# A change to a kernel

A Trainium2 kernel in Tile. Each change is traced through the code before it is run; then its result is given, and at the end why.

## The inputs

From the reference program:

~~~python
D_MODEL = 1024
BATCH = 1
SEQ = 256
DEPTH = 1
HEAD_DIM = 64
GRID_W = 64
NA_HEADS = 8
NA_WIN_ROWS = 8
NA_WIN_COLS = 16
NA_QCOL_BLOCK = 16
NA_KCOL_BLOCK = NA_QCOL_BLOCK + NA_WIN_COLS
DIL_CONFIGS = ((128, 1), (512, 4), (2048, 16))
DIL_HEADS_PER_GROUP = 4
DIL_N_GROUPS = len(DIL_CONFIGS)
DIL_QBLOCK = 64
ROT_DIM = HEAD_DIM // 4
ROPE_THETA = 500000.0
NA_WIDTH = NA_HEADS * HEAD_DIM
DIL_WIDTH = DIL_N_GROUPS * DIL_HEADS_PER_GROUP * HEAD_DIM
DIL_OUT_WIDTH = DIL_HEADS_PER_GROUP * HEAD_DIM
IN_WIDTH = 3 * NA_WIDTH + 3 * DIL_WIDTH + 2 * D_MODEL
PEER_HEADS = 8
PEER_NKEYS = 128
PEER_NEXPERTS = PEER_NKEYS * PEER_NKEYS
PEER_QDIM = 256
PEER_TOPK = 16
PEER_CHUNK = 256
PLE_DIM = 256
RMS_EPS = 1e-6
CHUNK = 64
Q_BLOCK = 128
MIX_WIDTH = D_MODEL
POOL_WIDTH = MIX_WIDTH // 2
POOL_WINDOWS = (2, 4, 8, 16)
POOL_GROUPS = len(POOL_WINDOWS)
POOL_GROUP_DIM = POOL_WIDTH // POOL_GROUPS
ATTN_WIDTH = MIX_WIDTH - POOL_WIDTH
DIFF_HEAD_DIM = 64
D_FF = 2816
EPS = 1e-6
def setup_inputs(seed=0):
    out = dict(first_inputs(seed))
    for name, value in second_inputs(seed + 1).items():
        if name != "x":
            out[name + "_2"] = value
    return out
def setup_inputs(seed=0):
    import zlib
    import numpy as np
    out = dict(_drawn_inputs(seed))
    spreads = {}
    factors = {'qk_norm_na': 3.072,
     'qk_norm_dil': 3.832,
     'norm_ple': 5.058,
     'lambda_q1_2': 2.919,
     'conv_b_2': 5.147,
     'pool_scale_2': 2.752,
     'attn_norm_g_2': 3.005,
     'norm_ffn_g_2': 3.534}
    for name, (base, spread) in spreads.items():
        noise = np.random.default_rng([zlib.crc32(name.encode()), seed]).standard_normal(out[name].shape)
        drawn = base * np.exp(spread * noise) if base else spread * noise
        out[name] = jnp.asarray(drawn.astype(out[name].dtype))
    for name, factor in factors.items():
        out[name] = (out[name] * factor).astype(out[name].dtype)
    return out
~~~

## The kernel

This version passes the check below. Parts that the changes do not touch are left out, as marked.

~~~python
from contextlib import ExitStack, contextmanager
import numpy as np
import concourse.bass as bass
import concourse.tile as tile
from concourse import mybir
from concourse._compat import with_exitstack
F32 = mybir.dt.float32
F32R = mybir.dt.float32r
F16 = mybir.dt.float16
BF = mybir.dt.bfloat16
I32 = mybir.dt.int32
U32 = mybir.dt.uint32
AF = mybir.ActivationFunctionType
OP = mybir.AluOpType
AX = mybir.AxisListType
PSUM = bass.MemoryType.PSUM
P = 128
S = 256
D = 1024
KD = D // P
EPS = 1e-6
NEG = -1.0e30
NKEY = 128
TOPK = 16
NROUTE = 48
NFIRST = 112
TAIL = 2
LJ = 1
TPLE = 3
TMIX = 3
RP = 2
PA = 2
PB = 2
PC = 0
PD = 1
PE_ = 2
PF = 1
# ... lines 38 to 41 left out
DP = 1
ROWAT = 1
DSQ = ((0, 0),)
EARLY = 4
HOOK = 3
ROW2 = 2
KORDER = (0, 2, 1, 3, 4, 6, 5, 7)
WARM = 8
QSTEP = 2
USTEP = 1
STEPS = (2, 1, 2)
WIDTH = (3, 6)
MIX_ORDER = (4, 5, 6, 0, 1, 2, 3, 7)
GSCALE = 16384.0
NPAIR = 22
G_MIX, G_FFN, G_PLE, G_MIX2, G_FFN2 = 0, 8, 16, 24, 32
QK_NA, QK_DIL, P_SCALE, A_GAIN, CONV_W, CONV_B = 40, 42, 44, 48, 52, 184
N_SMALL = 228
C_ID, C_BONE, C_INVF = 0, 128, 256
N_CONST = 257
ROW = [TOPK // (r + 1) for r in range(TOPK)]
OFF = [sum(ROW[:r]) for r in range(TOPK)]
NCAND = sum(ROW)
class HL:
    def __init__(self, hi, lo):
        self.hi, self.lo = hi, lo
    def __getitem__(self, i):
        return HL(self.hi[i], self.lo[i])
class Stream:
    def __init__(self, ctx, tc, nc, units, raw_bufs=4, part_bufs=3):
        self.tc, self.nc, self.units = tc, nc, units
        self.raw_bufs, self.ahead = raw_bufs, part_bufs - 1
        self.raw_pool = ctx.enter_context(tc.tile_pool(name="wraw", bufs=raw_bufs))
        self.part_pools = [ctx.enter_context(tc.tile_pool(name="wpart", bufs=part_bufs))]
        self.raw, self.part = {}, {}
        self.product = None
        self.loaded = self.split_to = self.used = 0
    def extend(self, ctx, bufs):
        self.part_pools.append(ctx.enter_context(self.tc.tile_pool(name="wpart2", bufs=bufs)))
        self.ahead += bufs
    def pieces(self, i, w):
        return [slice(0, w)] if i else [slice(0, w // 2), slice(w // 2, w)]
    def load(self, n):
        while self.loaded < min(n, len(self.units)):
            src = self.units[self.loaded]
            w = src.shape[1]
            r = self.raw_pool.tile([P, 1024], F32, name="wr", tag="wr")
            for c in self.pieces(self.loaded, w):
                self.nc.sync.dma_start(r[:, c], src[:, c])
            self.raw[self.loaded] = (r, w)
            self.loaded += 1
    def split(self, n):
        while self.split_to < min(n, len(self.units)):
            i = self.split_to
            self.load(i + 1)
            r, w = self.raw.pop(i)
            pool = self.part_pools[i % len(self.part_pools)]
            hi = pool.tile([P, 1024], F32R, name="wh", tag="wh")
            lo = pool.tile([P, 1024], F32R, name="wl", tag="wl")
            for c in self.pieces(i, w):
                self.last = [self.nc.scalar.activation(hi[:, c], r[:, c], AF.Copy).ins,
                             self.nc.vector.tensor_tensor(lo[:, c], r[:, c], hi[:, c].bitcast(F32), op=OP.subtract).ins]
            self.part[i] = HL(hi, lo)
            self.split_to += 1
            self.load(self.split_to + self.raw_bufs)
    @contextmanager
    def first(self):
        with ExitStack() as order:
            for e in self.last + ([] if self.product is None else [self.product]):
                order.enter_context(self.tc.issue_after(e))
            yield
    def get(self, ahead=None):
        i = self.used
        self.split(i + 1 + (self.ahead if ahead is None else ahead))
        self.used += 1
        return self.part.pop(i)
class Background:
    def __init__(self, stream):
        self.stream = stream
        self.jobs = []
        self.width = 1
    def add(self, gen):
        self.jobs.append(gen)
    def step(self, n=1):
        for _ in range(n):
            done = []
            for job in self.jobs[:self.width]:
                try:
                    with self.stream.first():
                        next(job)
                except StopIteration:
                    done.append(job)
            self.jobs = [j for j in self.jobs if j not in done]
    def drain(self):
        while self.jobs:
            self.step()
class Order:
    def __init__(self, tc, nc):
        self.tc, self.nc = tc, nc
        self.engines = [e.engine for e in (nc.tensor, nc.vector, nc.scalar)]
        self.start = self.stop = None
        self.last = {}
    def edge(self, after, before):
        info = mybir.DependencyInfo(mybir.DependencyClass.NoSync, mybir.DependencyReason.DATA)
        self.tc.add_manual_dep(after, before.name, info, reason="order")
    def in_turn(self, ins):
        for i, j in zip(ins, ins[1:]):
            self.edge(j.ins, i.ins)
    def begin(self):
        self.close()
        self.start, self.last = len(self.nc.cur_bb.bb.instructions), {}
    def end(self):
        if self.start is None:
            return
        for i in self.nc.cur_bb.bb.instructions[self.start:]:
            if i.engine in self.engines:
                if i.engine in self.last:
                    self.edge(i, self.last[i.engine])
                self.last[i.engine] = i
        self.start, self.stop = None, len(self.nc.cur_bb.bb.instructions)
    def close(self):
        if self.stop is None:
            return
        for i in self.nc.cur_bb.bb.instructions[self.stop:]:
            if i.engine in self.last and i.engine in self.engines[1:]:
                self.edge(i, self.last[i.engine])
        self.stop = None
def pause(n):
    for _ in range(n):
        yield
def run(gen):
    for _ in gen:
        pass
@with_exitstack
def block_kernel(ctx, tc, nc, a, out, dbg=None):
    TT, TS, STT, ACT = nc.vector.tensor_tensor, nc.vector.tensor_scalar, nc.vector.scalar_tensor_tensor, nc.scalar.activation
    MM = nc.tensor.matmul
    def debug(name, ap):
        if dbg is not None and name in dbg:
            nc.sync.dma_start(dbg[name], ap)
    cst = ctx.enter_context(tc.tile_pool(name="cst", bufs=1))
    keep = ctx.enter_context(tc.tile_pool(name="keep", bufs=1))
    pmm = ctx.enter_context(tc.tile_pool(name="pmm", bufs=2, space=PSUM))
    ptr = ctx.enter_context(tc.tile_pool(name="ptr", bufs=2, space=PSUM))
    def even(pool, shape, name, dtype=F32, bufs=None):
        t = pool.tile([P, 512 // (4 if dtype in (F32, U32) else 2)], dtype, name=name, **({} if bufs is None else {"bufs": bufs}))
        n = int(np.prod(shape))
        v = t[:, :n]
        if len(shape) > 1:
            v = v.rearrange("p (a b) -> p a b", a=shape[0])
        return v
    x = keep.tile([P, 2, D], F32, name="x")
    def load_x(n):
        for t in range(2):
            c = slice(n * 512, (n + 1) * 512)
            nc.sync.dma_start(x[:, t, c], a["x"][t][:, c])
    ident = cst.tile([P, P], F32, name="ident")
    nc.scalar.dma_start(ident, a["con"][:, :P])
    load_x(0)
    small = cst.tile([P, N_SMALL], F32, name="small")
    nc.scalar.dma_start(small, a["small"])
    nc.scalar.preload_act_table_set("natural_log_exp_and_others")
    eps = cst.tile([P, 1], F32, name="eps")
    nc.vector.memset(eps, EPS)
    ones = cst.tile([P, P], F32, name="ones")
    nc.vector.memset(ones, 1.0)
    p = ptr.tile([P, P], F32, name="warm", tag="mm")
    for i in range(WARM):
        nc.tensor.matmul(p, lhsT=ones, rhs=ones, start=True, stop=True)
    mhalf = cst.tile([P, 2], F32, name="mhalf")
    nc.vector.memset(mhalf, -0.5)
    identb = cst.tile([P, P], BF, name="identb")
    nc.vector.tensor_copy(identb, ident)
    sums = cst.tile([P, 8], F32, name="sums")
    cst.tile([P, 32], F32, name="room")
# ... lines 217 to 234 left out
    for g in range(NPAIR):
        units += [a["w_up"][g], a["w_up"][NPAIR + g]]
        if g > 2:
            units.append(a["w_down"][g - 3])
    units += [a["w_down"][g] for g in range(NPAIR - 3, NPAIR)]
    st = Stream(ctx, tc, nc, units, raw_bufs=4, part_bufs=3)
    st.load(1)
    load_x(1)
    st.load(4)
    bg = Background(st)
    order = Order(tc, nc)
    hT = HL(keep.tile([P, KD, S], F32R, name="h_hi"), keep.tile([P, KD, S], F32R, name="h_lo"))
    def mm3(o, l, r, start, stop):
        MM(o, lhsT=l.hi, rhs=r.hi, start=start, stop=False)
        MM(o, lhsT=l.hi, rhs=r.lo, start=False, stop=False)
        st.product = MM(o, lhsT=l.lo, rhs=r.hi, start=False, stop=stop).ins
    def split(dst, src):
        ins = ACT(dst.hi, src, AF.Copy)
        TT(dst.lo, src, dst.hi.bitcast(F32), op=OP.subtract)
        return ins
    def even_odd(ap):
        return ap.rearrange("p (t n) -> p n t", t=2)
    def in_order(ap):
        return ap.rearrange("p (n t) -> p n t", t=2)
    def rms_rstd(pool, small_pool=None):
        if small_pool is not None or isinstance(pool, type):
            own = small_pool or pool
            ss, rstd = own.tile([P, 2, 2], F32, name="ss"), own.tile([P, 2], F32, name="rstd")
        else:
            ss, rstd = even(pool, (2, 2), "ss"), even(pool, (2,), "rstd")
        for n in range(2):
            for t in range(2):
                junk = pool.tile([P, 512], BF, name=f"junk{int((n, t) in DSQ)}", bufs=1)
                c = slice(n * 512, (n + 1) * 512)
                if (n, t) in DSQ:
                    STT(junk, x[:, t, c], 1.0 / D, x[:, t, c], op0=OP.mult, op1=OP.mult, accum_out=ss[:, n, t:t + 1])
                else:
                    ACT(junk, x[:, t, c], AF.Square, scale=1.0 / 32, accum_out=ss[:, n, t:t + 1])
        STT(ss[:, 0, :], ss[:, 0, :], EPS, ss[:, 1, :], op0=OP.add, op1=OP.add)
        order.end()
        nc.gpsimd.tensor_tensor(rstd, ss[:, 0, :], mhalf, op=OP.pow)
        return rstd
    class Norm:
        def __init__(self, g0, ordered=False, second=None):
            self.g0, self.ordered, self.tiles, self.second = g0, ordered, {}, second
        def transposes(self, t, n):
            for k2 in (2 * n, 2 * n + 1):
                if k2 not in self.tiles:
                    if self.second is None and k2 >= 2:
                        p = pacc.tile([P, 512], F32, name=f"acc{2 * (k2 - 2)}")
                    else:
                        p = (ptr if k2 < 2 else self.second).tile([P, 512], F32, name="tr", tag="mm")
                    self.tiles[k2] = p.rearrange("p (j s) -> p j s", j=2)
                for j in range(2):
                    k = 2 * k2 + j
                    nc.tensor.transpose(self.tiles[k2][:, j, t * P:(t + 1) * P], x[:, t, k * P:(k + 1) * P], ident)
        def evacuate(self, n, part=slice(0, 4)):
            for k in KORDER[4 * n:4 * n + 4][part]:
                g = small[:, self.g0 + k:self.g0 + k + 1]
                src, dst = self.tiles[k // 2][:, k % 2, :], hT[:, k, :]
                if self.ordered:
                    src, dst = even_odd(src), HL(in_order(dst.hi), in_order(dst.lo))
                ACT(dst.hi, src, AF.Identity, scale=g)
                STT(dst.lo, src, g, dst.hi.bitcast(F32), op0=OP.mult, op1=OP.subtract)
        def rest(self):
            self.transposes(1, 1)
            self.evacuate(1)
    def token_row(pool, rstd, ordered=False):
        dg = pool.tile([P, 2, P], F32, name="dg", bufs=1)
        for t in range(2):
            TS(dg[:, t, :], ident, rstd[:, t:t + 1], None, op0=OP.mult)
        p = ptr.tile([P, S], F32, name="row", tag="mm")
        MM(p, lhsT=ones, rhs=dg, start=True, stop=True)
        row = pool.tile([P, S], F32, name="row", bufs=1)
        if ordered:
            ACT(in_order(row), even_odd(p), AF.Copy)
        else:
            ACT(row, p, AF.Copy)
        return row
    def rescale(pool, row, dst, bufs=2):
        for k in range(0, KD, 2):
            r = pool.tile([P, 2, S], F32, name="rsc", bufs=bufs)
            TT(r, hT.hi[:, k:k + 2, :].bitcast(F32), hT.lo[:, k:k + 2, :].bitcast(F32), op=OP.add)
            TT(r, r, row[:, None, :].to_broadcast([P, 2, S]), op=OP.mult)
            split(dst[:, k:k + 2, :], r)
            yield
    def feature_unit(o, w, rhs, half=None):
        for i, k in enumerate(KORDER):
            if i == HOOK and half is not None:
                half()
            mm3(o, w[:, k * P:(k + 1) * P], rhs[:, k, :], i == 0, i == KD - 1)
    def new_acc():
        return [pacc.tile([P, 512], F32, name=f"acc{i}") for i in range(4)]
    def token_unit(acc, w, lhs, k, first, last):
        for t in range(2):
            for n in range(2):
                mm3(acc[2 * t + n], lhs[:, k, t * P:(t + 1) * P], w[:, n * 512:(n + 1) * 512], first, last)
    def finish(acc, lhs_k, add, norm=None, tokens_first=False):
        if norm is not None:
            order.begin()
        ws = [st.get(len(lhs_k) - 1 - i) for i in range(len(lhs_k))]
        quarters = [(t, n) for t in range(2) for n in range(2)] if tokens_first else [(t, n) for n in range(2) for t in range(2)]
        for b, (t, n) in enumerate(quarters):
            for i, w in enumerate(ws):
                l, k = lhs_k[i]
                mm3(acc[2 * t + n], l[:, k, t * P:(t + 1) * P], w[:, n * 512:(n + 1) * 512], False, i == len(ws) - 1)
            add(t, n)
            if len(st.part_pools) > 1:
                st.split(st.used + max(1, b))
            elif b in (1, 3):
                st.split(st.used + b // 2 + 1)
            if norm is not None and b:
                if b == 3:
                    norm.evacuate(0, slice(EARLY, 4))
                norm.transposes(*quarters[b - 1])
                if b == 2:
                    norm.evacuate(0, slice(0, EARLY))
    def token_stage(acc, lhs, ks, add, norm, then={}, tail=None):
        tail = tail or TAIL
        for i, k in enumerate(ks[:-tail]):
            token_unit(acc, st.get(0 if i in then and not i else None), lhs, k, i == 0, False)
            if i in then:
                then[i]()
        finish(acc, [(lhs, k) for k in ks[-tail:]], add, norm)
    def add_to_x(acc):
        def add(t, n):
            c = slice(n * 512, (n + 1) * 512)
            TT(x[:, t, c], x[:, t, c], acc[2 * t + n], op=OP.add)
        return add
    with ExitStack() as ph:
        big = ph.enter_context(tc.tile_pool(name="b1", bufs=1))
        norm = Norm(G_MIX, second=ptr)
        for n in range(2):
            for t in range(2):
                if (t, n) != (1, 1):
                    norm.transposes(t, n)
            if n == 0:
                norm.evacuate(0)
        bones = big.tile([P, P], F32R, name="bones")
        rot = big.tile([P, 2, S], F32, name="rot")
        nc.sync.dma_start(rot, a["rot"])
        mask = big.tile([P, 2, 512], BF, name="mask")
        with tc.tile_pool(name="mraw", bufs=1) as nr:
            mraw = nr.tile([P, 1024], F32, name="mraw")
            nc.sync.dma_start(mraw, a["dil_mask"])
            nc.vector.tensor_copy(mask.rearrange("p a b -> p (a b)"), mraw)
            raw = nr.tile([P, P], F32, name="bones_raw")
            nc.sync.dma_start(raw, a["con"][:, C_BONE:C_BONE + P])
            ACT(bones, raw, AF.Copy)
        tiny = ph.enter_context(tc.tile_pool(name="t1", bufs=2))
        tiny.tile([P, 24], F32, name="room")
        wk = ph.enter_context(tc.tile_pool(name="w1", bufs=2))
        qkd = big.tile([P, 2, 6, S], F32, name="qkd")
        qka = big.tile([P, 2, 4, S], F32, name="qka")
        vv = big.tile([P, 2, 1280], F32, name="vv")
        gates = big.tile([P, 16, S], F32, name="gates")
        o_na = HL(big.tile([P, 4, S], F32R, name="ona_h"), big.tile([P, 4, S], F32R, name="ona_l"))
        o_dil = HL(big.tile([P, 2, S], F32R, name="odil_h"), big.tile([P, 2, S], F32R, name="odil_l"))
        banks = ExitStack()
        psc = banks.enter_context(tc.tile_pool(name="psc", bufs=2, space=PSUM))
        def head_norm(raw, sq, dst, g0, rope):
            ss = ptr.tile([P, 2, S], F32, name="tr", tag="mm")
            MM(ss, lhsT=bones, rhs=sq.hi, start=True, stop=False)
            MM(ss, lhsT=bones, rhs=sq.lo, start=False, stop=True)
            yield
            rs = wk.tile([P, 2, S], F32, name="rs")
            ACT(rs, ss, AF.Ln, scale=1.0 / 64, bias=eps)
            ACT(rs, rs, AF.Exp, scale=-0.5)
            qn = wk.tile([P, 2, S], F32, name="qn") if rope else dst
            for w in range(2):
                STT(qn[:, w, :], raw[:, w, :], small[:, g0 + w:g0 + w + 1], rs[:, w, :], op0=OP.mult, op1=OP.mult)
            yield
            if rope:
                r2 = wk.tile([P, 2, S], F32, name="r2")
                nc.vector.stream_shuffle(r2, qn, [i + 8 if i < 8 else i - 8 if i < 16 else i for i in range(32)])
                TT(qn, qn, rot[:, 0:1, :].to_broadcast([P, 2, S]), op=OP.mult)
                TT(r2, r2, rot[:, 1:2, :].to_broadcast([P, 2, S]), op=OP.mult)
                TT(dst, qn, r2, op=OP.add)
        def scores():
            return psc.tile([P, 1024], F32, name="sc")
        def dilated(cj):
            yield from pause(PA)
            both = [scores() for _ in range(2)]
            ins = []
            for qt in range(2):
                for sc in both:
                    ins.append(MM(sc[:, qt * 512:(qt + 1) * 512], lhsT=identb, rhs=mask[:, qt, :], start=True, stop=False))
            for qt in range(2):
                q = slice(qt * P, (qt + 1) * P)
                for g in range(3):
                    for h, sc in enumerate(both):
                        row = slice(64 * h, 64 * h + 64)
                        o = sc[:, qt * 512:(qt + 1) * 512]
                        o, keys = (o[:, :S], slice(0, S)) if g == 0 else (o[:, (g + 1) * P:(g + 2) * P], q)
                        ins.append(MM(o, lhsT=qkd[row, 0, 2 * g + cj, q], rhs=qkd[row, 1, 2 * g + cj, keys], start=False, stop=g == 2))
            order.in_turn(ins)
            yield
            rest = [dilated_rest(2 * cj + h, sc) for h, sc in enumerate(both)]
            for job in rest:
                bg.add(job)
                next(job)
        def dilated_rest(j, sc):
            po, cj = 64 * (j % 2), j // 2
            row = slice(po, po + 64)
            mx = tiny.tile([P, 8], F32, name="mx")
            nc.vector.tensor_reduce(mx[:, 0:2], sc.rearrange("p (a b) -> p a b", a=2), axis=AX.X, op=OP.max)
            TS(mx[:, 2:4], mx[:, 0:2], -0.125, None, op0=OP.mult)
            pr = wk.tile([P, 2, 512], F32, name="pr", tag="pr")
            for qt in range(2):
                ACT(pr[:, qt, :], sc[:, qt * 512:(qt + 1) * 512], AF.Exp, scale=0.125, bias=mx[:, 2 + qt:3 + qt], accum_out=mx[:, 4 + qt:5 + qt])
            nc.vector.reciprocal(mx[:, 6:8], mx[:, 4:6])
            for qt in range(2):
                TS(pr[:, qt, :], pr[:, qt, :], mx[:, 6 + qt:7 + qt], None, op0=OP.mult)
            yield from pause(1 + PB)
            pT = wk.tile([P, 4, S], F32, name="pT", tag="pT")
            for qt in range(2):
                p = ptr.tile([P, 4, P], F32, name="tr", tag="mm")
                for i in range(4):
                    nc.tensor.transpose(p[:, i, :], pr[:, qt, i * P:(i + 1) * P], ident)
                yield
                ACT(pT[:, :, qt * P:(qt + 1) * P], p, AF.Copy)
            yield from pause(PC)
            pv = ptr.tile([P, S], F32, name="pv", tag="mm")
            c = 512 + j * 64
            for kt in range(2):
                MM(pv[row, :], lhsT=vv[:, kt, c:c + 64], rhs=pT[:, kt, :], start=kt == 0, stop=False)
            for g in (1, 2):
                for t in range(2):
                    q = slice(t * P, (t + 1) * P)
                    MM(pv[row, q], lhsT=vv[:, t, c + g * S:c + g * S + 64], rhs=pT[:, g + 1, q], start=False, stop=g == 2 and t == 1)
            yield
            split(HL(o_dil.hi[row, cj, :], o_dil.lo[row, cj, :]), pv[row, :])
        def neighbourhood(hp):
            bias = wk.tile([P, 4, S], F32, name="pr", tag="pr")
            nc.sync.dma_start(bias, a["na_bias"][hp])
            yield
            yield from pause(PD)
            sc = scores()
            ins = []
            for qt in range(2):
                for hh in range(2):
                    i, po = 2 * hh + qt, 64 * hh
                    ins.append(MM(sc[:, i * S:(i + 1) * S], lhsT=qka[po:po + 64, 0, hp, qt * P:(qt + 1) * P],
                                  rhs=qka[po:po + 64, 1, hp, :], start=True, stop=True))
            order.in_turn(ins)
            yield
            pr = bias.rearrange("p a b -> p (a b)")
            STT(pr, sc, 0.125, pr, op0=OP.mult, op1=OP.add)
            mx = tiny.tile([P, 12], F32, name="mxn")
            nc.vector.tensor_reduce(mx[:, 0:4], pr.rearrange("p (a b) -> p a b", a=4), axis=AX.X, op=OP.max, negate=True)
            for i in range(4):
                ACT(pr[:, i * S:(i + 1) * S], pr[:, i * S:(i + 1) * S], AF.Exp, bias=mx[:, i:i + 1], accum_out=mx[:, 4 + i:5 + i])
            nc.vector.reciprocal(mx[:, 8:12], mx[:, 4:8])
            for i in range(4):
                TS(pr[:, i * S:(i + 1) * S], pr[:, i * S:(i + 1) * S], mx[:, 8 + i:9 + i], None, op0=OP.mult)
            yield from pause(1 + PE_)
            pT = wk.tile([P, 2, 2, S], F32, name="pTn", tag="pT")
            for hh in range(2):
                for qt in range(2):
                    p = ptr.tile([P, 2, P], F32, name="trn", tag="mm")
                    for kt in range(2):
                        c = (2 * hh + qt) * S + kt * P
                        nc.tensor.transpose(p[:, kt, :], pr[:, c:c + P], ident)
                    yield
                    ACT(pT[:, hh, :, qt * P:(qt + 1) * P], p, AF.Copy)
            yield from pause(PF)
            pv = ptr.tile([P, S], F32, name="pvn", tag="mm")
            for hh in range(2):
                for kt in range(2):
                    c = (2 * hp + hh) * 64
                    MM(pv[64 * hh:64 * hh + 64, :], lhsT=vv[:, kt, c:c + 64], rhs=pT[:, hh, kt, :], start=kt == 0, stop=kt == 1)
            yield
            neighbourhood.last = split(o_na[:, hp, :], pv)
        hP = mT = HL(big.tile([P, KD, S], F32R, name="hp_h"), big.tile([P, KD, S], F32R, name="hp_l"))
        for i, (c, n) in enumerate(((512, 512), (1024, 256), (0, 512))):
            ps = scores()
            per = 1024 // n
            for kk in range(KD // per):
                w = st.get(None if i or kk else 0)
                for kw in range(per):
                    k, cw = per * kk + kw, slice(kw * n, (kw + 1) * n)
                    for t in range(2):
                        mm3(ps[:, t * 512:t * 512 + n], hT[:, k, t * P:(t + 1) * P], w[:, cw], k == 0, k == 7)
                if i == 0 and kk == 0:
                    norm.rest()
                if i == 0 and kk == 1:
                    rstd = rms_rstd(wk, tiny)
            for t in range(2):
                ACT(vv[:, t, c:c + n], ps[:, t * 512:t * 512 + n], AF.Identity, scale=rstd[:, t:t + 1])
            if i == 0:
                run(rescale(wk, token_row(wk, rstd), hP))
        def heads(raw, sq, dst, g0, rope, jobs):
            yield from head_norm(raw, sq, dst, g0, rope)
            for job in jobs:
                bg.add(job)
        bg.width = WIDTH[0]
        late = ()
        for i in range(10):
            ps = pmm.tile([P, 2, S], F32, name="mm", tag="mm")
            for j in range(2):
                feature_unit(ps[:, j, :], st.get(), hP)
                if j == LJ:
                    run(late)
                bg.step(STEPS[0])
            raw = wk.tile([P, 2, S], F32, name="raw", bufs=3)
            ACT(raw, ps, AF.Copy)
            sf = wk.tile([P, 2, S], F32, name="sf")
            ACT(sf, ps, AF.Square)
            sq = HL(wk.tile([P, 2, S], F32R, name="sq_h"), wk.tile([P, 2, S], F32R, name="sq_l"))
            split(sq, sf)
            if i < 6:
                cj, g = divmod(i, 3)
                jobs = [dilated(cj)] if g == 2 else []
                late = heads(raw, sq, qkd[:, :, 2 * g + cj, :], QK_DIL, True, jobs)
            else:
                late = heads(raw, sq, qka[:, :, i - 6, :], QK_NA, False, [neighbourhood(i - 6)])
        for i in range(8):
            ps = pmm.tile([P, 2, S], F32, name="mm", tag="mm")
            for j in range(2):
                feature_unit(ps[:, j, :], st.get(), hP)
                if i == 0 and j == LJ:
                    run(late)
                bg.step(STEPS[1])
            ACT(gates[:, 2 * i:2 * i + 2, :], ps, AF.Copy)
        bg.drain()
        banks.close()
        banks = ExitStack()
        pacc = banks.enter_context(tc.tile_pool(name="pacc", bufs=1, space=PSUM))
        with tc.issue_after(neighbourhood.last.ins):
            for i in range(4):
                ACT(gates[:, i::4, :], gates[:, i::4, :], AF.Sigmoid)
        def branch(c):
            w = st.get()
            ps = pmm.tile([P, 2, S], F32, name="mm", tag="mm")
            for k in range(4):
                mm3(ps[:, 0, :], w[:, k * P:(k + 1) * P], o_na[:, k, :], k == 0, k == 3)
            for k in range(2):
                mm3(ps[:, 1, :], w[:, (4 + k) * P:(5 + k) * P], o_dil[:, k, :], k == 0, k == 1)
            m = wk.tile([P, 2, S], F32, name="mg")
            TT(m, ps, gates[:, c::8, :], op=OP.mult)
            ms = wk.tile([P, S], F32, name="ms")
            TT(ms, m[:, 0, :], m[:, 1, :], op=OP.add)
            split(mT[:, c, :], ms)
        acc = new_acc()
        for k in range(TAIL):
            branch(k)
        for k in range(KD - TAIL):
            branch(k + TAIL)
            token_unit(acc, st.get(), mT, k, k == 0, False)
        norm = Norm(G_FFN)
        finish(acc, [(mT, k) for k in range(KD - TAIL, KD)], add_to_x(acc), norm)
        debug("x1", x)
    with ExitStack() as ph:
        big = ph.enter_context(tc.tile_pool(name="b2", bufs=1))
        wk = ph.enter_context(tc.tile_pool(name="w2", bufs=2))
        G = big.tile([P, NFIRST, S], F32, name="G")
        sel = big.tile([P, S // 4, 4, 4], F16, name="sel")
        iota2 = big.tile([P, NKEY, 2], F16, name="iota2")
# ... lines 593 to 595 left out
        def scratch(n, shape=None, dtype=F32):
            v = work[:, used[0]:used[0] + n]
            used[0] += n
            if dtype != F32:
                v = v.bitcast(dtype)
            if shape is not None:
                names = "abcd"[:len(shape)]
                v = v.rearrange(f"p ({' '.join(names)}) -> p {' '.join(names)}", **dict(zip(names, shape)))
            return v
        class Scratch:
            @staticmethod
            def tile(shape, dtype, name, bufs=1):
                return scratch(int(np.prod(shape[1:])) // (2 if dtype == BF else 1), tuple(shape[1:]) if len(shape) > 2 else None, dtype)
# ... lines 609 to 617 left out
        sc = scratch(128, (8, TOPK))
# ... lines 619 to 629 left out
        def top16(src, vals, idx):
            nc.vector.max(vals[:, 0:8], src)
            nc.vector.max_index(idx[:, 0:8], vals[:, 0:8], src)
            nc.vector.match_replace(src, vals[:, 0:8], src, -3.0e38)
            nc.vector.max(vals[:, 8:16], src)
            nc.vector.max_index(idx[:, 8:16], vals[:, 8:16], src)
        def lists(i):
            for t in range(2):
                for j in range(2):
                    yield
                    top16(sS[t][:, 2 * i + j, :], vs[t][:, i, j, :], ixs[t][:, i, j, :])
        def scores(i):
            p = ptr.tile([P, 2, 2, NKEY], F32, name="trs", tag="mm")
            for t in range(2):
                for j in range(2):
                    MM(p[:, t, j, :], lhsT=qT[:, 2 * i + j, t * P:(t + 1) * P], rhs=kT[:, j, :], start=True, stop=True)
            for t in range(2):
                ACT(sS[t][:, 2 * i:2 * i + 2, :], p[:, t], AF.Identity, scale=rstd[:, t:t + 1])
            bg.add(lists(i))
        normed = ExitStack()
        hp = normed.enter_context(tc.tile_pool(name="hp", bufs=1))
        hP = HL(hp.tile([P, KD, S], F32R, name="hp_h"), hp.tile([P, KD, S], F32R, name="hp_l"))
        bg.width = 1
        for i in range(8):
            ps = pmm.tile([P, 2, S], F32, name="mm", tag="mm")
# ... lines 655 to 671 left out
        def tree(m, out):
            for n in (8, 4, 2):
                TT(m[:, :, :n], m[:, :, :n], m[:, :, n:2 * n], op=OP.add)
            TT(out, m[:, :, 0], m[:, :, 1], op=OP.add)
        def routing(t):
# ... lines 677 to 717 left out
            p = ptr.tile([P, 2, P], F16, name="tri", tag="mm")
            for i in range(2):
                nc.tensor.transpose(p[:, i, :], ids[:, i].rearrange("p k h -> p (k h)"), identh)
            pg = ptr.tile([P, P], F32, name="trr", tag="mm")
# ... lines 722 to 729 left out
        def gate_group(g, n):
            sl = slice(4 * g, 4 * g + 4)
            o = wk.tile([P, 4, 2, NKEY, 2], F16, name="onehot", tag="act")
# ... lines 733 to 737 left out
            p = ptr.tile([P, 4, NKEY], F32, name="trg", tag="mm")
# ... lines 739 to 748 left out
        def slot(i):
            return G[:, i, :] if i < NFIRST else G2[:, i - NFIRST, :]
        done = 0
        for i in range(NKEY):
            ps = pacc.tile([P, 512], F32, name=f"acc{i % 6 - 2}") if i % 6 > 1 else pmm.tile([P, 512], F32, name="mm", tag="mm")
# ... lines 754 to 762 left out
            if i == 7:
                normed.close()
                G2 = ph.enter_context(tc.tile_pool(name="G2", bufs=1)).tile([P, NKEY - NFIRST, S], F32, name="G2")
            n = 4 * done
            if n:
                ge = wk.tile([P, S], F32, name="ge")
# ... lines 769 to 781 left out
        held = []
        for i in range(NKEY):
            if i % 2 == 0:
                av = wk.tile([P, 2, 2, S], F32R, name="av", tag="act")
# ... lines 786 to 791 left out
        norm = Norm(G_PLE, second=pmm)
# ... lines 793 to 796 left out
    tab = tables.enter_context(tc.tile_pool(name="tables", bufs=1))
    trig = tab.tile([P, 2, S], F32, name="trig")
# ... lines 799 to 802 left out
    band = tab.tile([P, 4, 2, S], F32, name="band")
    pw = tab.tile([P, 4, P], F32, name="pw")
    def make_tables():
        invf = even(tab, (1,), "invf")
        nc.sync.dma_start(invf, a["con"][:, C_INVF:])
        posi = tab.tile([P, S], I32, name="posi")
        nc.sync.dma_start(posi, a["positions"].partition_broadcast(P))
        ang = tab.tile([P, S], F32, name="ang")
        nc.vector.tensor_copy(ang, posi)
        TS(ang, ang, invf, None, op0=OP.mult)
        rnd = tab.tile([P, S], F32, name="rnd")
        TS(rnd, ang, float(np.float32(1.0 / (2.0 * np.pi))), None, op0=OP.mult)
        TS(rnd, rnd, 12582912.0, None, op0=OP.add)
        TS(rnd, rnd, -12582912.0, None, op0=OP.add)
        rest = 2.0 * np.pi
# ... lines 818 to 821 left out
        wrap = tab.tile([P, S], F32, name="wrap")
# ... lines 823 to 829 left out
        lamr = tab.tile([P, 4, 64], F32, name="lamr")
# ... lines 831 to 837 left out
        cm = tab.tile([P, P], F32, name="cm")
# ... lines 839 to 844 left out
    with ExitStack() as ph:
        big = ph.enter_context(tc.tile_pool(name="b3", bufs=1))
        wk = ph.enter_context(tc.tile_pool(name="w3", bufs=2))
        pp = big.tile([P, 4, 512], F32, name="pp")
        def embed():
            praw = big.tile([P, 2, S], F32, name="praw")
            nc.sync.dma_start(praw, a["p"])
            pT = HL(big.tile([P, 2, S], F32R, name="p_h"), big.tile([P, 2, S], F32R, name="p_l"))
            split(pT, praw)
            wp = [st.get(1), st.get(1)]
            for i in range(4):
                t, n = divmod(i, 2)
                ps = pmm.tile([P, 512], F32, name="pp", tag="mm")
                for k in range(2):
                    mm3(ps, pT[:, k, t * P:(t + 1) * P], wp[k][:, n * 512:(n + 1) * 512], k == 0, k == 1)
                ACT(pp[:, i, :], ps, AF.Copy)
        acc = new_acc()
        sg = big.tile([P, 4, 512], F32, name="sg")
        rstd = None
        def begin():
            nonlocal rstd
            order.end()
            norm.rest()
            rstd = rms_rstd(wk)
            make_tables()
        def add(t, n):
            i, c = 2 * t + n, slice(n * 512, (n + 1) * 512)
            ACT(sg[:, i, :], acc[i], AF.Sigmoid, scale=rstd[:, t:t + 1])
            TT(sg[:, i, :], sg[:, i, :], pp[:, i, :], op=OP.mult)
            TT(x[:, t, c], x[:, t, c], sg[:, i, :], op=OP.add)
# ... lines 875 to 877 left out
    with ExitStack() as ph:
        big = ph.enter_context(tc.tile_pool(name="b4", bufs=1))
        wk = ph.enter_context(tc.tile_pool(name="w4", bufs=2))
        qk = big.tile([P, 2, 4, S], F32, name="qk")
        vp = big.tile([P, 2, 2, 512], F32, name="vp")
        mix = HL(big.tile([P, KD, S], F32R, name="mx_h"), big.tile([P, KD, S], F32R, name="mx_l"))
        def rope(raw, dst):
            r2 = wk.tile([P, 2, S], F32, name="r2")
            nc.vector.stream_shuffle(r2, raw, [i ^ 16 for i in range(32)])
            r1 = wk.tile([P, 2, S], F32, name="r1")
            TT(r1, raw, trig[:, 0:1, :].to_broadcast([P, 2, S]), op=OP.mult)
            TT(r2, r2, trig[:, 1:2, :].to_broadcast([P, 2, S]), op=OP.mult)
            TT(dst, r1, r2, op=OP.add)
        def differential(h):
            yield from pause(D0)
            base = psc.tile([P, 2, 512], F32, name="sc")
# ... lines 894 to 906 left out
            for qt in range(2):
# ... lines 908 to 912 left out
                pr = wk.tile([P, 2, e], F32, name=f"prd{qt}")
# ... lines 914 to 921 left out
            p = ptr.tile([P, 3, P], F32, name="tra", tag="mm")
# ... lines 923 to 926 left out
            aT = wk.tile([P, 3, P], F32, name="aT")
            ACT(aT, p, AF.Copy)
            yield from pause(1 + D2)
            po_ = ptr.tile([P, 2, P], F32, name="tro", tag="mm")
# ... lines 931 to 936 left out
            on = wk.tile([P, 2, P], F32, name="on")
# ... lines 938 to 944 left out
            p = ptr.tile([P, S], F32, name="trx", tag="mm")
# ... lines 946 to 948 left out
            of = wk.tile([P, S], F32, name="of")
            TS(even_odd(of), in_order(p), small[:, A_GAIN + h:A_GAIN + h + 1], 1.0 - lam_init, op0=OP.mult, op1=OP.mult)
            split(mix[:, 4 + h, :], of)
        def pooling(g):
            p = ptr.tile([P, S], F32, name="trp", tag="mm")
# ... lines 954 to 956 left out
            dT = wk.tile([P, S], F32, name="dT")
            ACT(dT, p, AF.Copy)
            yield from pause(1 + DP)
            p = ptr.tile([P, S], F32, name="trq", tag="mm")
            MM(p, lhsT=pw[:, g, :], rhs=dT, start=True, stop=True)
            yield
            of = wk.tile([P, S], F32, name="of")
            TS(of, p, small[:, P_SCALE + g:P_SCALE + g + 1], None, op0=OP.mult)
            split(mix[:, g, :], of)
        def token_block(then={}):
            ps = pmm.tile([P, 2, S], F32, name="mm", tag="mm")
# ... lines 968 to 981 left out
        def to_values(which, c, ps):
            for t in range(2):
                ACT(vp[:, which, t, c * S:(c + 1) * S], ps[:, t, :], AF.Identity, scale=rstd[:, t:t + 1])
        def begin2():
            nonlocal rstd
            norm2.rest()
            rstd = rms_rstd(wk)
        def rows2():
            nonlocal rstd
            row = token_row(wk, rstd, True)
            p = ptr.tile([P, 2, P], F32, name="trr", tag="mm")
            for t in range(2):
                nc.tensor.transpose(p[:, t, :], row[:, t * P:(t + 1) * P], ident)
            rstd = even(wk, (2,), "rstdn")
            nc.vector.tensor_copy(rstd, p[:, :, 0])
            TT(trig, trig, row[:, None, :].to_broadcast([P, 2, S]), op=OP.mult)
        bg.width = WIDTH[1]
# ... lines 999 to 1001 left out
        psc = banks.enter_context(tc.tile_pool(name="psc", bufs=2, space=PSUM))
# ... lines 1003 to 1005 left out
        for h in range(4):
            ps = pmm.tile([P, 2, S], F32, name="mm", tag="mm")
# ... lines 1008 to 1010 left out
            raw = wk.tile([P, 2, S], F32, name="raw", bufs=3)
# ... lines 1012 to 1023 left out
        pacc = banks.enter_context(tc.tile_pool(name="pacc", bufs=1, space=PSUM))
        debug("mix", mix.hi.bitcast(F32))
        acc = new_acc()
        norm = Norm(G_FFN2, ordered=True)
        token_stage(acc, mix, MIX_ORDER, add_to_x(acc), norm, tail=TMIX)
        debug("x4", x)
    tables.close()
    with ExitStack() as ph:
        big = ph.enter_context(tc.tile_pool(name="b5", bufs=1))
        wk = ph.enter_context(tc.tile_pool(name="w5", bufs=2))
        fg = big.tile([P, D], F32, name="fg")
        nc.sync.dma_start(fg, a["final_g"].partition_broadcast(P))
        acc = new_acc()
        def up(j, g):
            ps = (ptr if j else pmm).tile([P, 1, S], F32, name="up", tag="mm")
            first = g == 0 and j == 0
            feature_unit(ps[:, 0, :], st.get(0 if first else None), hT, norm.rest if first else None)
            return ps[:, 0, :]
        def gated(g, pair):
            ys = []
            for j, ps in enumerate(pair):
                ct = j * NPAIR + g
                taps = [small[:, CONV_W + 3 * ct + i:CONV_W + 3 * ct + i + 1] for i in range(3)]
                u = wk.tile([P, S], F32, name=f"u{j}")
                TT(u, ps, row, op=OP.mult)
                y = wk.tile([P, S], F32, name=f"y{j}")
# ... lines 1050 to 1053 left out
            sl = wk.tile([P, S], F32, name="sl")
            ACT(sl, ys[0], AF.Silu)
            sm = wk.tile([P, S], F32, name="sm")
            TT(even_odd(sm), in_order(sl), in_order(ys[1]), op=OP.mult)
            f = HL(wk.tile([P, 1, S], F32R, name="f_h", bufs=4), wk.tile([P, 1, S], F32R, name="f_l", bufs=4))
# ... lines 1059 to 1076 left out
        held = [(f, 0) for f in fs[NPAIR - TAIL:]]
        order.close()
        ss = even(big, (2, 2), "ss_out")
        rstd = even(big, (2,), "rstd_out")
        ys = [wk.tile([P, D], F32, name="yo") for _ in range(2)]
        def add(t, n):
            add_to_x(acc)(t, n)
            c = slice(n * 512, (n + 1) * 512)
            junk = wk.tile([P, 512], BF, name="junk")
            ACT(junk, x[:, t, c], AF.Square, scale=1.0 / 32, accum_out=ss[:, t, n:n + 1])
            TT(ys[t][:, c], x[:, t, c], fg[:, c], op=OP.mult)
            if n == 0:
                return
            TS(ss[:, t, 0:1], ss[:, t, 0:1], ss[:, t, 1:2], EPS, op0=OP.add, op1=OP.add)
            nc.gpsimd.tensor_tensor(rstd[:, t:t + 1], ss[:, t, 0:1], mhalf[:, 0:1], op=OP.pow)
            for i in range(2) if t else ():
                TS(ys[i][:, :512], ys[i][:, :512], rstd[:, i:i + 1], None, op0=OP.mult)
                ACT(ys[i][:, 512:], ys[i][:, 512:], AF.Identity, scale=rstd[:, i:i + 1])
                for c in (slice(0, 512), slice(512, D)):
                    nc.sync.dma_start(out[i][:, c], ys[i][:, c])
        finish(acc, held, add, tokens_first=True)
        debug("x5", x)
    banks.close()
EVEN_ODD = np.concatenate([np.arange(0, S, 2), np.arange(1, S, 2)])
ROPE = np.tile(np.concatenate([np.arange(16) + o for o in (0, 32, 16, 48)]), 2)
def _cols(w):
    k, n = w.shape
    return w.reshape(k // P, P, n // P, P).transpose(2, 1, 0, 3).reshape(n // P, P, k)
def _blocks(w, c=S):
    n, k = w.shape[1], 1024 // c
    return w.reshape(KD // k, k, P, n // c, c).transpose(3, 0, 2, 1, 4).reshape(n // c * (KD // k), P, k * c)
def _per_partition(v):
    return np.asarray(v).reshape(-1, P).T
# ... lines 1110 to 1144 left out
    row, col = np.divmod(np.arange(S), 64)
# ... lines 1146 to 1166 left out
    rot = np.zeros((P, 2, S), np.float32)
# ... lines 1168 to 1180 left out
def kernel(**inputs):
    import concourse.bacc as bacc
    from concourse.bass_utils import run_bass_kernel_spmd
    arrays = _arrays(inputs)
    nc = bacc.Bacc("TRN2", target_bir_lowering=False, num_devices=1)
    a = {n: nc.dram_tensor(f"in_{n}_dram", v.shape, mybir.dt.from_np(v.dtype), kind="ExternalInput").ap() for n, v in arrays.items()}
    out = nc.dram_tensor("out_0_dram", (2, P, D), F32, kind="ExternalOutput").ap()
    with tile.TileContext(nc) as tc:
        block_kernel(tc, nc, a, out)
    r = run_bass_kernel_spmd(nc, [{f"in_{n}_dram": v for n, v in arrays.items()}], core_ids=[0])
    return r.results[0]["out_0_dram"].transpose(1, 0, 2).reshape(1, S, D)
~~~

## The check

Each version is built for the chip and then run in the instruction-level simulator with its race detector on. The run must end, and the outputs must be finite and agree with the reference within bounds. A version can fail by a data race, a semaphore race, a deadlock, NaN or inf, wrong values, a read of memory that it has not written, or a refusal by the build. The simulator fills memory that was never written with NaN and refuses most reads of bytes that still belong to an earlier tile. Tile gives a tile its slot at its first write; tiles of one tag take their slots in the order in which the code first writes them, while other ready work may be reordered; a deadlock over slots is found when the kernel is built.

## Change 1, to the kernel above

~~~diff
--- before.py
+++ after.py
@@ -29,7 +29,7 @@
 TPLE = 3
 TMIX = 3
 RP = 2
-PA = 2
+PA = 3
 PB = 2
 PC = 0
 PD = 1
@@ -47,6 +47,7 @@
 ROW2 = 2
 KORDER = (0, 2, 1, 3, 4, 6, 5, 7)
 WARM = 8
+FILL = 5
 QSTEP = 2
 USTEP = 1
 STEPS = (2, 1, 2)
@@ -80,7 +81,7 @@
         self.part_pools.append(ctx.enter_context(self.tc.tile_pool(name="wpart2", bufs=bufs)))
         self.ahead += bufs
     def pieces(self, i, w):
-        return [slice(0, w)] if i else [slice(0, w // 2), slice(w // 2, w)]
+        return [slice(0, w)] if i > 1 else [slice(0, w // 2), slice(w // 2, w)]
     def load(self, n):
         while self.loaded < min(n, len(self.units)):
             src = self.units[self.loaded]
@@ -238,7 +239,7 @@
             units.append(a["w_down"][g - 3])
     units += [a["w_down"][g] for g in range(NPAIR - 3, NPAIR)]
     st = Stream(ctx, tc, nc, units, raw_bufs=4, part_bufs=3)
-    st.load(1)
+    st.load(2)
     load_x(1)
     st.load(4)
     bg = Background(st)
@@ -277,6 +278,7 @@
     class Norm:
         def __init__(self, g0, ordered=False, second=None):
             self.g0, self.ordered, self.tiles, self.second = g0, ordered, {}, second
+            self.last = {}
         def transposes(self, t, n):
             for k2 in (2 * n, 2 * n + 1):
                 if k2 not in self.tiles:
@@ -287,7 +289,7 @@
                     self.tiles[k2] = p.rearrange("p (j s) -> p j s", j=2)
                 for j in range(2):
                     k = 2 * k2 + j
-                    nc.tensor.transpose(self.tiles[k2][:, j, t * P:(t + 1) * P], x[:, t, k * P:(k + 1) * P], ident)
+                    self.last[n] = nc.tensor.transpose(self.tiles[k2][:, j, t * P:(t + 1) * P], x[:, t, k * P:(k + 1) * P], ident)
         def evacuate(self, n, part=slice(0, 4)):
             for k in KORDER[4 * n:4 * n + 4][part]:
                 g = small[:, self.g0 + k:self.g0 + k + 1]
@@ -372,13 +374,12 @@
                 norm.evacuate(0)
         bones = big.tile([P, P], F32R, name="bones")
         rot = big.tile([P, 2, S], F32, name="rot")
-        nc.sync.dma_start(rot, a["rot"])
         mask = big.tile([P, 2, 512], BF, name="mask")
-        with tc.tile_pool(name="mraw", bufs=1) as nr:
-            mraw = nr.tile([P, 1024], F32, name="mraw")
+        def constants():
+            mraw, raw = gates[:, 0:4, :].rearrange("p a b -> p (a b)"), gates[:, 4, :P]
+            nc.sync.dma_start(rot, a["rot"])
             nc.sync.dma_start(mraw, a["dil_mask"])
             nc.vector.tensor_copy(mask.rearrange("p a b -> p (a b)"), mraw)
-            raw = nr.tile([P, P], F32, name="bones_raw")
             nc.sync.dma_start(raw, a["con"][:, C_BONE:C_BONE + P])
             ACT(bones, raw, AF.Copy)
         tiny = ph.enter_context(tc.tile_pool(name="t1", bufs=2))
@@ -392,6 +393,8 @@
         o_dil = HL(big.tile([P, 2, S], F32R, name="odil_h"), big.tile([P, 2, S], F32R, name="odil_l"))
         banks = ExitStack()
         psc = banks.enter_context(tc.tile_pool(name="psc", bufs=2, space=PSUM))
+        p = psc.tile([P, 1024], F32, name="sc")
+        order.in_turn([norm.last[0]] + [nc.tensor.matmul(p[:, :P], lhsT=ones, rhs=ones, start=True, stop=True) for _ in range(FILL)])
         def head_norm(raw, sq, dst, g0, rope):
             ss = ptr.tile([P, 2, S], F32, name="tr", tag="mm")
             MM(ss, lhsT=bones, rhs=sq.hi, start=True, stop=False)
@@ -429,41 +432,38 @@
                         ins.append(MM(o, lhsT=qkd[row, 0, 2 * g + cj, q], rhs=qkd[row, 1, 2 * g + cj, keys], start=False, stop=g == 2))
             order.in_turn(ins)
             yield
-            rest = [dilated_rest(2 * cj + h, sc) for h, sc in enumerate(both)]
-            for job in rest:
-                bg.add(job)
-                next(job)
-        def dilated_rest(j, sc):
-            po, cj = 64 * (j % 2), j // 2
-            row = slice(po, po + 64)
-            mx = tiny.tile([P, 8], F32, name="mx")
-            nc.vector.tensor_reduce(mx[:, 0:2], sc.rearrange("p (a b) -> p a b", a=2), axis=AX.X, op=OP.max)
-            TS(mx[:, 2:4], mx[:, 0:2], -0.125, None, op0=OP.mult)
-            pr = wk.tile([P, 2, 512], F32, name="pr", tag="pr")
+            prs = []
+            for sc in both:
+                mx = tiny.tile([P, 8], F32, name="mx")
+                nc.vector.tensor_reduce(mx[:, 0:2], sc.rearrange("p (a b) -> p a b", a=2), axis=AX.X, op=OP.max)
+                TS(mx[:, 2:4], mx[:, 0:2], -0.125, None, op0=OP.mult)
+                pr = wk.tile([P, 2, 512], F32, name="pr", tag="pr")
+                for qt in range(2):
+                    ACT(pr[:, qt, :], sc[:, qt * 512:(qt + 1) * 512], AF.Exp, scale=0.125, bias=mx[:, 2 + qt:3 + qt], accum_out=mx[:, 4 + qt:5 + qt])
+                nc.vector.reciprocal(mx[:, 6:8], mx[:, 4:6])
+                for qt in range(2):
+                    TS(pr[:, qt, :], pr[:, qt, :], mx[:, 6 + qt:7 + qt], None, op0=OP.mult)
+                prs.append(pr)
+            yield from pause(1 + PB)
+            pTs = [wk.tile([P, 4, S], F32, name="pT", tag="pT") for _ in prs]
             for qt in range(2):
-                ACT(pr[:, qt, :], sc[:, qt * 512:(qt + 1) * 512], AF.Exp, scale=0.125, bias=mx[:, 2 + qt:3 + qt], accum_out=mx[:, 4 + qt:5 + qt])
-            nc.vector.reciprocal(mx[:, 6:8], mx[:, 4:6])
-            for qt in range(2):
-                TS(pr[:, qt, :], pr[:, qt, :], mx[:, 6 + qt:7 + qt], None, op0=OP.mult)
-            yield from pause(1 + PB)
-            pT = wk.tile([P, 4, S], F32, name="pT", tag="pT")
-            for qt in range(2):
-                p = ptr.tile([P, 4, P], F32, name="tr", tag="mm")
-                for i in range(4):
-                    nc.tensor.transpose(p[:, i, :], pr[:, qt, i * P:(i + 1) * P], ident)
+                ps = [ptr.tile([P, 4, P], F32, name="tr", tag="mm") for _ in prs]
+                for p, pr in zip(ps, prs):
+                    for i in range(4):
+                        nc.tensor.transpose(p[:, i, :], pr[:, qt, i * P:(i + 1) * P], ident)
                 yield
-                ACT(pT[:, :, qt * P:(qt + 1) * P], p, AF.Copy)
+                for p, pT in zip(ps, pTs):
+                    ACT(pT[:, :, qt * P:(qt + 1) * P], p, AF.Copy)
             yield from pause(PC)
             pv = ptr.tile([P, S], F32, name="pv", tag="mm")
-            c = 512 + j * 64
-            for kt in range(2):
-                MM(pv[row, :], lhsT=vv[:, kt, c:c + 64], rhs=pT[:, kt, :], start=kt == 0, stop=False)
-            for g in (1, 2):
-                for t in range(2):
-                    q = slice(t * P, (t + 1) * P)
-                    MM(pv[row, q], lhsT=vv[:, t, c + g * S:c + g * S + 64], rhs=pT[:, g + 1, q], start=False, stop=g == 2 and t == 1)
-            yield
-            split(HL(o_dil.hi[row, cj, :], o_dil.lo[row, cj, :]), pv[row, :])
+            ins = []
+            for i, (g, kt, q) in enumerate([(0, 0, slice(0, S)), (0, 1, slice(0, S))] + [(g, t, slice(t * P, (t + 1) * P)) for g in (1, 2) for t in range(2)]):
+                for h, pT in enumerate(pTs):
+                    c = 512 + (2 * cj + h) * 64 + g * S
+                    ins.append(MM(pv[64 * h:64 * h + 64, q], lhsT=vv[:, kt, c:c + 64], rhs=pT[:, g + 1 if g else kt, q], start=i == 0, stop=i == 5))
+            order.in_turn(ins)
+            yield
+            split(o_dil[:, cj, :], pv)
         def neighbourhood(hp):
             bias = wk.tile([P, 4, S], F32, name="pr", tag="pr")
             nc.sync.dma_start(bias, a["na_bias"][hp])
@@ -499,10 +499,12 @@
                     ACT(pT[:, hh, :, qt * P:(qt + 1) * P], p, AF.Copy)
             yield from pause(PF)
             pv = ptr.tile([P, S], F32, name="pvn", tag="mm")
-            for hh in range(2):
-                for kt in range(2):
+            ins = []
+            for kt in range(2):
+                for hh in range(2):
                     c = (2 * hp + hh) * 64
-                    MM(pv[64 * hh:64 * hh + 64, :], lhsT=vv[:, kt, c:c + 64], rhs=pT[:, hh, kt, :], start=kt == 0, stop=kt == 1)
+                    ins.append(MM(pv[64 * hh:64 * hh + 64, :], lhsT=vv[:, kt, c:c + 64], rhs=pT[:, hh, kt, :], start=kt == 0, stop=kt == 1))
+            order.in_turn(ins)
             yield
             neighbourhood.last = split(o_na[:, hp, :], pv)
         hP = mT = HL(big.tile([P, KD, S], F32R, name="hp_h"), big.tile([P, KD, S], F32R, name="hp_l"))
@@ -519,10 +521,12 @@
                     norm.rest()
                 if i == 0 and kk == 1:
                     rstd = rms_rstd(wk, tiny)
+                if i == 0 and kk == 2:
+                    constants()
+                if i == 1 and kk == 0:
+                    run(rescale(wk, token_row(wk, rstd), hP))
             for t in range(2):
                 ACT(vv[:, t, c:c + n], ps[:, t * 512:t * 512 + n], AF.Identity, scale=rstd[:, t:t + 1])
-            if i == 0:
-                run(rescale(wk, token_row(wk, rstd), hP))
         def heads(raw, sq, dst, g0, rope, jobs):
             yield from head_norm(raw, sq, dst, g0, rope)
             for job in jobs:
~~~

### Trace

1. The hunks in order:
- `PA` goes from 2 to 3, and `FILL = 5` is new.
- `pieces` halves units 0 and 1, and `st.load(2)` now precedes `load_x(1)`.
- `Norm` gains `self.last`, which records the last transpose of each `n`.
- The pool `mraw` goes. `constants()` stages the mask and bones in `gates` and also loads `rot`.
- Five filler matmuls go into one `psc` tile named `sc`.
- `dilated` handles both heads in one generator: two `pr`, two `pT`, pairs of `ptr` tiles, and one `pv` holding both heads.
- The `pv` matmuls of `neighbourhood` alternate heads.
- `constants()` runs at i=0, kk=2. The rescale runs at i=1, kk=0.

2. Stream. Could load and split disagree on unit 1? Both call `self.pieces(i, w)` with the same index, so unit 1 gets two DMAs over [0,w/2) and [w/2,w), then two ACT/TT pairs over the same slices. `self.last` holds the final pair. `load(2)` then `load(4)` stays within `raw_bufs=4`. Every byte is covered.

3. `norm.last[0]`. The loop calls `transposes(0,0)` and `transposes(1,0)` with n=0, so key 0 exists before the filler line. `in_turn` takes `.ins` of the transpose's result, as the kernel does with matmul and activation results. Whether the transpose returns such an object is not shown by a printed line; that is a small remaining doubt. Each edge runs from a later PE instruction to an earlier one, so no cycle arises.

4. Filler tile. Does it fit the banks? `[P,1024]` F32 is 4 KiB, two banks. `psc` with 2 bufs takes four banks, `pmm` two, `ptr` two: eight. The name `sc` matches `scores()`, and names act as tags here (`big.tile(..., name="ona_h")` inside `HL(...)` has no variable to name it). So it shares the two slots. It is written by PE and never read, like `warm`, and is released after the fifth matmul. The `ps` of i=0 takes the other slot, and i=1 takes the filler's slot, again written by PE. Operand `ones` is memset much earlier. Legal.

5. `constants()`. Who writes the staged bytes? `mraw = gates[:, 0:4, :]` is 4·256 = 1024 floats, filled by `a["dil_mask"]` before `tensor_copy`. `raw = gates[:, 4, :P]` is filled by its DMA before `ACT(bones, raw, ...)`. The name `gates` is bound before the call. For i=0, n=512, per=2, kk runs 0..3, so kk=2 occurs. First readers: `bones` and `rot` in `head_norm`, run at i=1 of the ten-unit loop; `mask` in `dilated`, later still. `gates[:, 0:2]` is first overwritten in the later gates loop. Tile tracks that write-after-read on the same tile. The waits that went with the `mraw` pool's release have nothing left to protect.

6. Moved rescale. For i=1, n=256, per=4, kk is 0..1, so kk=0 occurs and the call runs once. `rstd` comes from i=0, kk=1. `token_row` takes a `ptr` slot; the `tr` tiles of `norm` were released by `norm.rest()` at i=0, kk=0. `hP` is first read by `feature_unit` after this whole loop. The `vv` scaling of i=0 needs only `rstd`. No reader precedes its writer.

7. `dilated`, counted in nexts with PA=3, PB=2, PC=0: 1–3 pause, 4 scores, 5 softmax, 6–7 pause, 8 transposes qt0, 9 copies and transposes qt1, 10 copies and `pv`, 11 split. `dilated(0)` is added at i=3, j=1 with two nexts per call: it reaches 4 at i=4 j=0 and ends at i=6 j=0. `dilated(1)` is added at i=6 j=1, so the two do not overlap.

8. Could the slots deadlock? Both `ptr` slots are held from next 8 to next 9. For `dilated(1)`, next 8 is at i=8 j=0. `run(late)` at i=8 j=1 then wants a `ptr` slot for `ss`, before next 9 is emitted. The freeing ACT copies depend only on the transposes and on `st.last`, the split of a weight unit. That split needs feature matmuls of earlier units, whose `sq` and `raw` slots depend on earlier `ss` tiles, not on this one. So the copies can issue, `ss` gets one slot, and the second qt1 tile follows once `Ln` has read `ss`.

9. Tag `pr`: 2 slots. Writers in order: both heads of `dilated(1)` at i=7 j=1, then the bias of neighbourhood 0 in the same step, which waits for the qt1 transposes at i=8 j=1. Does that bias DMA, on the sync queue, starve the weights that those transposes need? If u is the unit fetched at i=7 j=1, splitting reaches u+2 and loading reaches about u+6. The split that next 9 follows is u+4, whose load is already ahead of the bias. No loop.
Neighbourhood 1's bias (i=8 j=1) takes the other `pr`. Neighbourhood 2's bias (i=9 j=1) follows neighbourhood 0's last transposes, its next 10 in that unit. Neighbourhood 3 is held by width 3 until neighbourhood 0 ends, in the gates loop. Tag `pT` and `psc` follow the same order: `dilated(1)` frees both `sc` at next 5, before neighbourhood 0's scores at i=8 j=0.

10. Shared `pv`. Do the two open groups spoil each other? h=0 writes partitions 0–63, h=1 writes 64–127, in one bank, each with `start=i == 0`. The Trainium skill's page on PSUM says a start clears bits only in the bank's 32-partition quadrants that the matmul writes, and that groups in different quadrants are independent. Quadrants {0,1} and {2,3} are disjoint. Per head: i=0 starts over 256 columns, i=1 adds, i=2..5 add onto columns 0–127, 128–255, 0–127, 128–255, all with bits set. Both matmuls use K=128, so these are column tiles, not row tiles; the same page permits different column tiles in one bank. `neighbourhood` has the same shape with kt=0,1.

11. Indices. `c = 512 + (2 * cj + h) * 64 + g * S` reaches at most 512+192+512+64 = 1280, the width of `vv`. `pT` index is kt for g=0, else g+1, as in the removed code. `split(o_dil[:, cj, :], pv)` writes all 128 partitions from a fully written `pv`, and its TT has one PSUM input.

12. Weighing. `_arrays`, `differential`, `pooling` and other left-out parts are untouched by the diff. No fault was found. The riskiest new access is the interleaved accumulation in one `pv` bank, closed by `pv[64 * h:64 * h + 64, q]` lying in separate quadrants. Next is the paired hold of both `ptr` slots, closed by the copies depending only on earlier work. The forecast is that the version passes.

Verdict before the run: it passes the check (chance of passing: 86 in 100).

### Result

The version passed the check. It also gave the right result on a Trainium2 chip.

## Why change 1 passed

A near version deadlocked:

~~~text
DeadlockException: Deadlock detected!
Tile pr_1200 (needed by I-1201, InstActivation from kernel.py::442) is waiting for a slot of tag 'pr' (without tag= or offset=, a tile's tag is its name) of pool 'w1' (bufs=2); all of that tag's slots are held by pr_1186, pr_1191.
Tile wh_2126 (needed by I-2128, InstActivation from kernel.py::103) is waiting for a slot of tag 'wh' (without tag= or offset=, a tile's tag is its name) of pool 'wpart' (bufs=3); all of that tag's slots are held by wh_2015, wh_2050, wh_2095.
[cut]
~~~

From that version to this one:

~~~diff
--- before.py
+++ after.py
@@ -30,5 +30,5 @@
 TMIX = 3
 RP = 2
-PA = 4
+PA = 3
 PB = 2
 PC = 0
~~~

The tightest place is tag `pr` of pool `w1`, with two slots. `dilated` fills both `pr` tiles in one step, and `neighbourhood` loads its bias into the same tag.

With `PA = 3`, `dilated(1)` is added at i=6 j=1 and advances twice per call. Its fifth next, the softmax, is the first step of i=7 j=1. There it stands ahead of the newly added `neighbourhood(0)` in `self.jobs`. First writes run head 0, head 1, bias, and the bias takes a slot after head 0's qt1 transposes.

With `PA = 4` that first step only writes scores, so the bias comes first. Then come head 0 and head 1, and head 1 is the third tile. That fits the message: `pr_1200`, needed by an activation, waits while `pr_1186` (likely the bias) and `pr_1191` (likely head 0) hold the slots. Head 0 frees its slot only after qt1, whose `ptr` tile is first written after head 1's qt0 tile, and the transposes into that tile read `pr_1200`. The bias is freed by later `ptr` tiles. The loop closes; the `wh` wait is likely a consequence.

The rule is two slots for tag `pr`, granted in the order of first writes. It comes from the code, the message and the stated check.

The trace in hindsight. Step 9 decided it: "both heads of `dilated(1)` at i=7 j=1, then the bias of neighbourhood 0 in the same step" is the order that `PA = 4` reverses. It did not note that one more pause breaks it, and step 12 ranked the shared `pv` and the `ptr` hold above it.

Step 8 is false in "depend only on the transposes and on `st.last`": the copies also first-write `pTs`, so they need `pT` slots. Those are free, since `dilated(0)` issues its `pv` matmuls at i=5 j=1.

Step 4's guess that names act as tags is stated outright by the message. The pass settles step 3's doubt about the transpose's return value. The counts of steps 7 and 9 recount correctly.

To carry over. When a generator comes to fill every slot of a tag at once and a pause count changes, list the order of first writes of that tag across all background jobs, step by step, and check that no other job's tile that is freed only by work behind the pair falls before or between the pair.
